# A change to a kernel

A Trainium2 kernel in raw Bass. Each change is traced through the code before it is run; then its result is given, and at the end why.

## The inputs

From the reference program:

~~~python
D_MODEL = 1024
BATCH = 1
SEQ = 512
DEPTH = 1
CHUNK = 64
CONV_WIDTH = D_MODEL // 2
CONV_GROUPS = 8
CONV_K = 3
ATTN_HEADS = 8
HEAD_DIM = 64
ATTN_WIDTH = ATTN_HEADS * HEAD_DIM
N_BRANCH = 2
Q_BLOCK = 128
FFN_HIDDEN = 2816
FFN_CONV_K = 3
EPS = 1e-6
IN_SPLITS = (CONV_WIDTH, CONV_WIDTH, CONV_WIDTH, ATTN_WIDTH, ATTN_WIDTH, ATTN_WIDTH, ATTN_HEADS, N_BRANCH * D_MODEL)
IN_WIDTH = sum(IN_SPLITS)
DEPTH_2 = 2
N_META = 16
N_MIXERS = 2
EXPAND = 2
D_INNER = EXPAND * D_MODEL
RMS_EPS = 1e-6
N_RWKV_LAYERS = (DEPTH_2 + 1) // 2
N_MLA_LAYERS = DEPTH_2 // 2
RWKV_HEAD = 64
RWKV_HEADS = D_INNER // RWKV_HEAD
DECAY_LORA = 64
AAA_LORA = 64
RWKV_WIDTHS = (D_INNER, D_INNER, D_INNER, D_INNER, DECAY_LORA, AAA_LORA)
N_LERP = len(RWKV_WIDTHS)
RWKV_IN = sum(RWKV_WIDTHS)
GN_EPS = 64e-5
MLA_HEADS = 16
QK_NOPE = 128
QK_ROPE = 64
V_HEAD = 128
Q_LORA = 512
KV_LORA = 256
MLA_IN = Q_LORA + KV_LORA + QK_ROPE + D_INNER
ROPE_THETA = 10000.0
_drawn_inputs = setup_inputs
def setup_inputs(seed=0):
    out = dict(first_inputs(seed))
    for name, value in second_inputs(seed + 1).items():
        if name != "x":
            out[name + "_2"] = value
    return out
def setup_inputs(seed=0):
    import zlib
    import numpy as np
    out = dict(_drawn_inputs(seed))
    spreads = {}
    factors = {'b_gate': 5.887,
     'rwkv_k_k_2': 3.159,
     'rwkv_ln_w_2': 3.003,
     'mla_q_norm_2': 5.014,
     'mla_kv_norm_2': 3.589,
     'rwkv_ln_b_2': 3.854}
    for name, (base, spread) in spreads.items():
        noise = np.random.default_rng([zlib.crc32(name.encode()), seed]).standard_normal(out[name].shape)
        drawn = base * np.exp(spread * noise) if base else spread * noise
        out[name] = __import__('jax').numpy.asarray(drawn.astype(out[name].dtype))
    for name, factor in factors.items():
        out[name] = (out[name] * factor).astype(out[name].dtype)
    return out
~~~

## The kernel

This version passes the check below. Parts that the changes do not touch are left out, as marked.

~~~python
import itertools
import math
from contextlib import ExitStack
import numpy as np
import concourse.bass as bass
from concourse import mybir
F32 = mybir.dt.float32
F32R = mybir.dt.float32r
BF16 = mybir.dt.bfloat16
ALU = mybir.AluOpType
ACT = mybir.ActivationFunctionType
AX_X = mybir.AxisListType.X
AX_XY = mybir.AxisListType.XY
P = 128
# ... lines 15 to 31 left out
C = 64
# ... lines 33 to 36 left out
MH = 16
# ... lines 38 to 50 left out
ROWS_USED = [sum(n for _, n in rows) for rows in ROWS]
# ... lines 52 to 57 left out
def program(nc, io, out):
    with ExitStack() as base:
# ... lines 60 to 64 left out
        def region(kb):
            at = [int((kb + PARTS_KB) * 1024)]
            def put(name, shape, dt=F32):
                size = 4
                for n in shape[1:]:
                    size *= n
                with ExitStack() as room:
                    if at[0]:
                        room.enter_context(nc.sbuf_tensor(f"below_{name}", [P, at[0] // 4], F32))
                    buf = room.enter_context(nc.sbuf_tensor(name, shape, dt))
                at[0] += -(-size // 64) * 64
                put.end = at[0] / 1024 - PARTS_KB
                return buf
            return put
# ... lines 79 to 91 left out
        put = region(-PARTS_KB)
# ... lines 93 to 103 left out
        def load_unit(sp, u, s, src, first=False):
            if not first:
                sp.wait_ge(split_ready, u - 1)
            _, k, n = src.shape
# ... lines 108 to 142 left out
        class Norm:
            def __init__(self, x, tiles, halves, width, gain, bank, kb, slots=2, r=None):
                n = norms_before[0]
                put = region(kb)
# ... lines 147 to 233 left out
        low = region(0)
# ... lines 235 to 237 left out
        at_hi = low("at_hi", [P, 4, T1], F32R)
        at_lo = low("at_lo", [P, 4, T1], F32R)
        h_hi = low("h_hi", [P, KD, T1], F32R)
        h_lo = low("h_lo", [P, KD, T1], F32R)
        v_rows = low("v_rows", [P, QB, 512])
        decay = low("decay", [P, T1], F32R)
        q_main, q_bias = (low(n, [P, 2, T1], F32R) for n in ("q_main", "q_bias"))
        k_main, k_bias = (low(n, [P, 2, T1], F32R) for n in ("k_main", "k_bias"))
        a_p, a_pT = (low(n, [P, 2, T1]) for n in ("a_p", "a_pT"))
        cc = low("cc", [P, T1])
        cprod = low("cprod", [P, T1 + 2])
        cu = low("cu", [P, 2, T1])
        cz = low("cz", [P, T1])
        head_col = low("head_col", [P, HEADS1])
        a_nm, a_sum, a_rs = (low(n, [P, 2]) for n in ("a_nm", "a_sum", "a_rs"))
        x_ss = low("x_ss", [P, 3, QB + 1])
        assert low.end <= 151, low.end
        put = region(0)
        x_rows = put("x_rows", [P, QB, D])
        x_sq = put("x_sq", [P, D])
        p_rows = put("p_rows", [P, 3, P])
        x_diag = put("x_diag", [P, QB + 1, P])
        meta_rows = put("meta_rows", [N_META, D])
        fl = region(48)("fl", [P, 7, T1])
        put = region(96)
        mix_hi = put("mix_hi", [P, KD, T1], F32R)
        mix_lo = put("mix_lo", [P, KD, T1], F32R)
        m_t = region(64)("m_t", [P, 3, T1])
        put = region(0)
        act_hi = put("act_hi", [P, KF, T1], F32R)
        act_lo = put("act_lo", [P, KF, T1], F32R)
        h2_hi = put("h2_hi", [P, KD, T1], F32R)
        h2_lo = put("h2_lo", [P, KD, T1], F32R)
        up_raw = put("up_raw", [P, 4, T1 + 2])
        up_c = put("up_c", [P, 2, 3, T1])
        up_silu = put("up_silu", [P, T1])
        up_prod = put("up_prod", [P, 2, T1])
        assert put.end <= 147, put.end
        xg_hi, xg_lo = region(28)("xg_hi", [P, KD, T1], F32R), region(72)("xg_lo", [P, KD, T1], F32R)
        norm_ffn = Norm(lambda j: xT[:, j, 0:T1], KD, HALVES1, D, lambda j: prm("g_ffn", j), 6, 8, slots=0)
        put = region(0)
        norm_ffn.sq = put("ffn_sq", [P, KD, T1])
        norm_ffn.r, norm_ffn.ln = put("ffn_r", [P, T1]), put("ffn_ln", [P, T1])
        norm_ffn.y = put("ffn_y", [P, 4, T1])
        assert put.end <= 28
        put = region(147.75)
        g_mask = put("g_mask", [P, P])
        lv_mask = put("lv_mask", [P, 6, C])
        ident_2 = put("ident_2", [P, C])
        halves_ones = put("halves_ones", [P, P])
        restart = put("restart", [P, TP])
        u_meta, meta_T = put("u_meta", [P, KD, N_META]), put("meta_T", [P, KD, N_META])
        g_both, g_eps = put("g_both", [P, KD]), put("g_eps", [P, KD])
        ec, ec_c = put("ec", [P, NC_]), put("ec_c", [P, NC_])
        assert put.end <= 155, put.end
        lv_diag = region(25)("lv_diag", [P, 7, C])
        put = region(88)
        lora_w = put("lora_w", [P, KD, P])
        lora_mu = put("lora_mu", [P, KD, P])
        uT = put("uT", [P, KD, 1 + T2])
        dx = put("dx", [P, KD, T2])
        x2T = put("x2T", [P, KD, T1])
        LV_PAD = put.end
        assert LV_PAD <= 145.25
        sq_v = region(112.75)("sq_v", [P, KD, T1])
        put = region(64)
        ln_u, r_u = put("ln_u", [P, T1]), put("r_u", [P, T1])
        ln_f, r_f = xT[:, 5, 0:T1], xT[:, 7, 0:T1]
        put = region(-PARTS_KB)
        mixed = [put(f"mixed_{n}", [P, KD, T2]) for n in "rkvg"]
        KEEP = 46
        assert put.end <= KEEP
        h_kept = nc.dram_tensor("h_kept", [P, KD, T2], F32, kind="Internal").ap()
        w_in = io["w_in"][0]
        w_conv, w_attn = io["w_out_conv"][0], io["w_out_attn"][0]
        w_o = io["w_o"][0]
        w_up = io["w_up"][0]
        w_down = io["w_down"][0].rearrange("(k p) n -> p k n", p=P)
        rw_in = io["rwkv_w_in_2"][0]
        rw_view = rw_in.rearrange("(k p) n -> p k n", p=P)
        raw_k = [r[:, 0:1024].rearrange("p (k n) -> p k n", k=KD) for r in raw]
        CB, CC, CIN, QC, KC, VC, FC_, GC = 0, 512, 1024, 1536, 2048, 2560, 3072, 3080
        F_ROW = 64
        FROWS = slice(F_ROW, F_ROW + HEADS1)
        IN_UNITS = [("f", 0, 0), ("q", 0, 0), ("k", 0, 0), ("conv", 0, 0)] + [("v", j, 0) for j in range(4)] + [("conv", 0, 1)]
        FIRST_FILL = len(IN_UNITS)
        FILL_KINDS = [
            [[("conv", 0, 2)], [("conv", 1, 0), ("conv", 1, 1)], [("conv", 1, 2), ("conv", 2, 0)], [("q", 1, 0), ("k", 1, 0), ("conv", 2, 1)]],
            [[("conv", 2, 2)], [("conv", 3, 0), ("conv", 3, 1)], [("conv", 3, 2), ("gate", 0, 0)], [("q", 2, 0), ("k", 2, 0), ("gate", 1, 0)]],
            [[("gate", 2, 0)], [("gate", 3, 0), ("gate", 4, 0)], [("gate", 5, 0), ("gate", 6, 0)], [("q", 3, 0), ("k", 3, 0), ("gate", 7, 0)]],
            [[("gate", 8, 0)], [("gate", 9, 0), ("gate", 10, 0)], [("gate", 11, 0), ("gate", 12, 0)],
             [("gate", 13, 0), ("gate", 14, 0), ("gate", 15, 0)]],
        ]
        STEP_FILLS = {}
        for _i in range(4):
            for _b in range(QB):
                STEP_FILLS[_i, _b] = range(len(IN_UNITS), len(IN_UNITS) + len(FILL_KINDS[_i][_b]))
                IN_UNITS += FILL_KINDS[_i][_b]
        U_OUT, U_O, U_UP, U_DOWN = (UNITS[n][0] for n in ("out", "o", "up", "down"))
        assert len(IN_UNITS) == U_OUT
        USES = [sum(1 for n in range(u) if n % 2 == u % 2 and IN_UNITS[n][0] != "v") for u in range(U_OUT)]
        free = [sem(f"free{s}") for s in range(2)]
        x_step = sem("x_step")
        h_mm, h_hi_ev, h_lo_ev = sem("h_mm"), sem("h_hi_ev"), sem("h_lo_ev")
        f_step, v_out, c_step, cz_hi, qk_act = (sem(n) for n in ("f_step", "v_out", "c_step", "cz_hi", "qk_act"))
        a_scores, a_max, a_exp, a_norm = (sem(n) for n in ("a_scores", "a_max", "a_exp", "a_norm"))
        a_turned, a_pt, a_pv = sem("a_turned"), sem("a_pt"), sem("a_pv")
        at_h, at_l = sem("at_h"), sem("at_l")
        m_step = sem("m_step")
        x1_done = sem("x1_done")
        f_added, u_added, v_added = sem("f_added"), sem("u_added"), sem("v_added")
# ... lines 349 to 691 left out
                nc.scalar.activation(xg_hi[:, j, :], xT[:, j, 0:T1], ACT.Copy, scale=prm("g_ffn", j)).then_inc(h_hi_ev, 1)
                nc.scalar.activation(norm_ffn.sq[:, j, :], xT[:, j, 0:T1], ACT.Square).then_inc(sq_ready, 1)
            norm_ffn.act_r(act)
            for j in range(KD):
                act.wait_ge(y_ready, j + 1)
                nc.scalar.activation(h2_hi[:, j, :], norm_ffn.y[:, j % 4, 0:T1], ACT.Copy).then_inc(act_hi_ready, 1)
            for n in range(2 * KF + 4):
                if LATE <= n < 2 * KF:
                    up_out(act, n)
                if n >= 4 and n % 2 == 0:
                    up_silu_of(act, (n - 4) // 2)
                elif n >= 5:
                    up_hi_of(act, (n - 5) // 2)
                if 2 <= n < 2 * KF + 2:
                    up_last_tap(act, n - 2)
            act.wait_ge(s_in, N_IN + 16)
            for j in range(KD):
                for t in range(2):
                    nc.scalar.activation(lora_mu[:, j, 64 * t:64 * t + 64], lora_w[:, j, 64 * t:64 * t + 64], ACT.Copy,
                                         scale=prm("mu", 8 * (4 + t) + j)).then_inc(lora_ev, 1)
            nc.scalar.preload_act_table_set(LOG_EXP)
            for p, m in enumerate(X2_ORDER):
                act.wait_ge(x2_done, p + 1)
                nc.scalar.activation(sq_v[:, m, :], x2T[:, m, :], ACT.Square, scale=g_eps[:, m:m + 1]).then_inc(e_sq, 1)
                nc.scalar.activation(xT[:, m, 0:T1], x2T[:, m, :], ACT.Square).then_inc(e_sq, 1)
            for which, (ln, r) in enumerate(((ln_u[:], r_u[:]), (ln_f, r_f))):
                act.wait_ge(e_sum, which + 1)
                nc.scalar.activation(ln, ps[:, 4 + which, :], ACT.Ln, scale=1.0 / D,
                                     bias=eps_col[:, 4 - 4 * which:5 - 4 * which]).then_inc(e_r, 1)
                act.wait_ge(e_r, 2 * which + 1)
                nc.scalar.activation(r, ln, ACT.Exp, scale=-0.5).then_inc(e_r, 1)
            nc.scalar.preload_act_table_set(SIGMOID)
            act.wait_ge(lo_used, 1)
            halves = wa_in[:].rearrange("p (a b) -> p a b", a=2)
            nc.scalar.activation(halves[0:64], ps[0:64, 2:4, 0:T2 // 2], ACT.Tanh).then_inc(lora_ev, 1)
            nc.scalar.activation(halves[64:128], ps[64:128, 2:4, 0:T2 // 2], ACT.Copy).then_inc(lora_ev, 1)
        def up_out(act, n):
            u = U_UP + n
            act.wait_ge(unit_done, u + 1)
            act.wait_ge(taps, 2 * (n - 4) + 2)
            nc.scalar.activation(up_raw[:, n % 4, 2:2 + T1], ps[:, u % 2, :], ACT.Copy).then_inc(free[u % 2], 1)
        def up_last_tap(act, n):
            s = (U_UP + n) % 2
            act.wait_ge(free[s], FREE_IN[s] + n // 2 + 1)
            if n >= 2:
                act.wait_ge(taps, 2 * (n - 2) + 1)
            nc.scalar.activation(up_c[:, n % 2, 0, :], up_raw[:, n % 4, 2:2 + T1], ACT.Copy,
                                 scale=prm("cf2", n // 2 + KF * (n % 2))).then_inc(up_w2, 1)
        def up_silu_of(act, i):
            act.wait_ge(taps, 4 * i + 2)
            if i:
                act.wait_ge(up_step, i)
            nc.scalar.activation(up_silu[:], up_c[:, 0, 2, :], ACT.Silu).then_inc(up_gate, 1)
        def up_hi_of(act, i):
            act.wait_ge(up_step, i + 1)
            if i == 12:
                act.wait_ge(cst2, CONSTANTS)
            nc.scalar.activation(act_hi[:, i, :], up_prod[:, i % 2, :], ACT.Copy).then_inc(up_hi, 1)
        def unit_dve(dve, u):
            kind, j, part = IN_UNITS[u]
            src, s = ps[:, u % 2, :], u % 2
            if kind == "conv" and part:
                dve.wait_ge(unit_done, u + 1)
            if kind == "conv" and part == 1:
                u_cc = IN_UNITS.index(("conv", j, 0))
                dve.wait_ge(free[u_cc % 2], USES[u_cc] + 1)
                nc.vector.tensor_tensor(cprod[:, 2:2 + T1], cc[:], src, ALU.mult).then_inc(free[s], 1)
            elif kind == "conv" and part == 2:
                dve.wait_ge(c_step, 4 * j + 3)
                nc.vector.tensor_tensor(cz[:], cu[:, 0, :], src, ALU.mult).then_inc(free[s], 1)
                dve.wait_ge(cz_hi, j + 1)
                nc.vector.tensor_tensor(conv_lo[:, j, :], cz[:], conv_hi[:, j, :].bitcast(F32), ALU.subtract).then_inc(c_step, 1)
            elif kind == "q":
                for e in range(2):
                    dve.wait_ge(qk_act, 8 * j + 2 + 2 * e)
                    mv = nc.vector.scalar_tensor_tensor(out=q_main[own1[1 - e], e, :], in0=ps[own1[e], s, :], scalar=HD1 ** -0.5,
                                                        in1=q_main[own1[e], e, :].bitcast(F32), op0=ALU.mult, op1=ALU.subtract)
                mv.then_inc(free[s], 1)
            elif kind == "k":
                dve.wait_ge(unit_done, u + 1)
                for e in range(2):
                    nc.vector.tensor_scalar(k_bias[own1[1 - e], e, :], decay[own1[1 - e], :].bitcast(F32),
                                            head_col[own1[1 - e], 2 * j + e:2 * j + e + 1], None, ALU.mult)
                for e in range(2):
                    dve.wait_ge(qk_act, 8 * j + 6 + 2 * e)
                    mv = nc.vector.tensor_tensor(k_bias[own1[e], e, :], ps[own1[e], s, :], k_main[own1[e], e, :].bitcast(F32),
                                                 ALU.subtract)
                mv.then_inc(free[s], 1)
        def conv_taps(dve, u):
            j, s = IN_UNITS[u][1], u % 2
            dve.wait_ge(free[s], USES[u] + 1)
            nc.vector.tensor_scalar(cu[:, 0, :], cprod[:, 2:2 + T1], prm("cm", 8 + j), None, ALU.mult).then_inc(c_step, 1)
            for k in range(2):
                dve.wait_ge(c_step, 4 * j + 1 + k)
                nc.vector.scalar_tensor_tensor(out=cu[:, 1 - k, :], in0=cprod[:, k:k + T1], scalar=prm("cm", 4 * k + j),
                                               in1=cu[:, k, :], op0=ALU.mult, op1=ALU.add).then_inc(c_step, 1)
        def at_low(dve, i):
            dve.wait_ge(at_h, i + 1)
            nc.vector.tensor_tensor(at_lo[:, i, :], ps[:, 6 + i % 2, :], at_hi[:, i, :].bitcast(F32), ALU.subtract).then_inc(at_l, 1)
        def front_dve(dve):
            dve.wait_ge(x_step, QB + 1)
            nc.vector.tensor_scalar(x_ss[:, 1, :], x_ss[:, 0, :], 1.0 / D, EPS, ALU.mult, ALU.add).then_inc(x_step, 1)
            dve.wait_ge(p_turned, P_TURNED)
            for g in range(3):
                n = ROWS_USED[g]
                nc.vector.tensor_copy(params[:, g * P:g * P + n], ps[:, 0, g * P:g * P + n]).then_inc(p_turned, 1)
            dve.wait_ge(x_step, X_ROOT)
            for t in range(QB + 1):
                nc.vector.tensor_scalar(x_diag[:, t, :], ident[:], x_ss[:, 2, t:t + 1], None, ALU.mult).then_inc(x_step, 1)
            dve.wait_ge(p_turned, P_COPIED)
            nc.vector.tensor_scalar(prm("b_gate", 0, 16), prm("b_gate", 0, 16), 0.5, None, ALU.mult).then_inc(p_turned, 1)
# ... lines 803 to 828 left out
            nc.vector.tensor_tensor(u_meta[:], ps[:, 6, 0:KD * N_META].rearrange("p (k n) -> p k n", k=KD),
                                    prm("pre", 0, KD).unsqueeze(2).to_broadcast([P, KD, N_META]), ALU.mult).then_inc(meta_step, 1)
            unit_dve(dve, 8)
            for i in range(4):
                for b in range(QB):
                    x, n = QB * i + b, (b + 1) * P
                    for h in range(2):
                        dve.wait_ge(a_scores, 2 * x + h + 1)
                        nc.vector.tensor_reduce(a_nm[:, h:h + 1], ps[:, 2 + h, 0:n], AX_X, ALU.max, negate=True).then_inc(a_max, 1)
                    dve.wait_ge(a_exp, 2 * x + 2)
                    nc.vector.reciprocal(a_rs[:], a_sum[:]).then_inc(a_norm, 1)
                    dve.wait_ge(a_norm, 3 * x + 1)
                    for h in range(2):
                        nc.vector.tensor_scalar(a_p[:, h, 0:n], a_p[:, h, 0:n], a_rs[:, h:h + 1], None, ALU.mult).then_inc(a_norm, 1)
                    fills = STEP_FILLS[i, b]
                    if IN_UNITS[fills[0]][0::2] == ("conv", 2):
                        conv_taps(dve, IN_UNITS.index(("conv", IN_UNITS[fills[0]][1], 1)))
                    unit_dve(dve, fills[0])
                    if b == 0 and i:
                        at_low(dve, i - 1)
                    if x:
                        dve.wait_ge(a_pv, x)
                    for h in range(2):
                        dve.wait_ge(a_turned, 2 * x + h + 1)
                        nc.vector.tensor_copy(a_pT[:, h, 0:n], ps[:, 4 + h, 0:n]).then_inc(a_pt, 1)
                    for u in fills[1:]:
                        unit_dve(dve, u)
            at_low(dve, 3)
            for m in range(8):
                dve.wait_ge(unit_done, U_OUT + m + 1)
                if m:
                    dve.wait_ge(m_step, 4 * m)
                for e, bank in enumerate(out_banks(m)):
                    nc.vector.scalar_tensor_tensor(out=m_t[:, e, :], in0=gates[:, 8 * e + m, :], scalar=1.0, in1=ps[:, bank, :],
                                                   op0=ALU.add, op1=ALU.mult).then_inc(m_step, 1)
                dve.wait_ge(m_step, 4 * m + 2)
                nc.vector.tensor_tensor(m_t[:, 2, :], m_t[:, 0, :], m_t[:, 1, :], ALU.add).then_inc(m_step, 1)
                dve.wait_ge(at_h, 4 + m + 1)
                nc.vector.scalar_tensor_tensor(out=mix_lo[:, m, :], in0=m_t[:, 2, :], scalar=0.5, in1=mix_hi[:, m, :].bitcast(F32),
                                               op0=ALU.mult, op1=ALU.subtract).then_inc(m_step, 1)
            for m in range(8):
                dve.wait_ge(unit_done, U_O + m + 1)
                nc.vector.tensor_tensor(xT[:, m, 0:T1], xT[:, m, 0:T1], ps[:, 4 + m % 2, :], ALU.add).then_inc(x1_done, 1)
                if m >= 2:
                    ffn_add(dve, m - 1)
                xg_low(dve, m)
            nc.vector.memset(up_raw[:, :, 0:2], 0.0).then_inc(up_lo, 1)
            dve.wait_ge(up_lo, 1)
            dve.wait_ge(rs_ready, norm_ffn.n0 + 1)
            late_out(dve, 0)
            for j in range(KD):
                nc.vector.scalar_tensor_tensor(out=norm_ffn.y[:, j % 4, 0:T1], in0=xT[:, j, 0:T1], scalar=prm("g_ffn", j),
# ... lines 881 to 895 stand in the diff
                nc.vector.tensor_tensor(up_prod[:, i % 2, :], up_silu[:], up_c[:, 1, 2, :], ALU.mult).then_inc(up_step, 1)
                if i:
                    up_low(dve, i - 1)
            up_low(dve, KF - 1)
            dve.wait_ge(unit_done, U_DOWN)
            nc.vector.memset(uT[:, :, 0:1], 0.0).then_inc(meta_step, 1)
            nc.vector.tensor_copy(uT[:, :, 1:1 + N_META], u_meta[:]).then_inc(meta_step, 1)
            early_pads(dve)
            for p, m in enumerate(X2_ORDER):
                if m % 4 == 3:
                    dve.wait_ge(unit_done, U_DOWN + KF - 1 + p // 4)
                else:
                    dve.wait_ge(x2_mm, 3 * (p // 4) + m % 4 + 1)
                nc.vector.tensor_tensor(x2T[:, m, :], xT[:, m, 0:T1], ps[:, m, :], ALU.add).then_inc(x2_done, 1)
                if 2 <= p < KD - 1:
                    u_add(dve, p - 1)
            for p in range(1, KD - 1):
                dve.wait_ge(e_sq, 2 * p + 2)
                if p >= 2:
                    dve.wait_ge(v_added, p - 1)
                acc = xT[:, X2_ORDER[0], 0:T1]
                nc.vector.tensor_tensor(acc, acc, xT[:, X2_ORDER[p], 0:T1], ALU.add).then_inc(v_added, 1)
            dve.wait_ge(x2_done, KD)
            dve.wait_ge(meta_step, 6)
            dve.wait_ge(e_r, 2)
            for j in range(KD):
                nc.vector.scalar_tensor_tensor(out=uT[:, j, 1 + N_META:1 + T2], in0=x2T[:, j, :], scalar=g_both[:, j:j + 1],
                                               in1=r_u[:], op0=ALU.mult, op1=ALU.mult).then_inc(dx_ready, 1)
                dve.wait_ge(dx_ready, 2 * j + 1)
                nc.vector.tensor_tensor(dx[:, j, :], uT[:, j, 0:T2], uT[:, j, 1:1 + T2], ALU.subtract).then_inc(dx_ready, 1)
            dve.wait_ge(dx_ready, 2 * KD)
            for t in range(4):
                if t == 2:
                    middle_pads(dve)
                    decay_scan(dve, 0)
                for j in range(KD):
                    nc.vector.scalar_tensor_tensor(out=mixed[t][:, j, :], in0=dx[:, j, :], scalar=prm("mu", 8 * t + j),
                                                   in1=uT[:, j, 1:1 + T2], op0=ALU.mult, op1=ALU.add).then_inc(mx_done, 1)
            dve.wait_ge(e_r, 4)
            for j in range(KD):
                nc.vector.scalar_tensor_tensor(out=x2T[:, j, :], in0=x2T[:, j, :], scalar=prm("g_f", j), in1=r_f,
                                               op0=ALU.mult, op1=ALU.mult).then_inc(mx_done, 1)
            late_pads(dve)
        def u_add(dve, p):
            dve.wait_ge(e_sq, 2 * p + 1)
            if p >= 2:
                dve.wait_ge(u_added, p - 1)
            acc = sq_v[:, X2_ORDER[0], :]
            nc.vector.tensor_tensor(acc, acc, sq_v[:, X2_ORDER[p], :], ALU.add).then_inc(u_added, 1)
        def ffn_add(dve, j):
            dve.wait_ge(sq_ready, j + 1)
            if j >= 2:
                dve.wait_ge(f_added, j - 1)
# ... lines 949 to 957 left out
        def late_out(dve, n):
            u = U_UP + n
            dve.wait_ge(unit_done, u + 1)
            nc.vector.tensor_tensor(up_raw[:, n % 4, 2:2 + T1], ps[:, u % 2, :], norm_ffn.r[:, 0:T1], ALU.mult).then_inc(free[u % 2], 1)
# ... lines 962 to 967 left out
                nc.vector.scalar_tensor_tensor(out=up_c[:, ab, 1 + k, :], in0=up_raw[:, n % 4, 1 - k:1 - k + T1],
                                               scalar=prm(("cf1", "cf0")[k], n // 2 + KF * ab), in1=up_c[:, ab, k, :],
                                               op0=ALU.mult, op1=ALU.add).then_inc(taps, 1)
        def up_low(dve, i):
            dve.wait_ge(up_hi, i + 1)
            nc.vector.tensor_tensor(act_lo[:, i, :], up_prod[:, i % 2, :], act_hi[:, i, :].bitcast(F32), ALU.subtract).then_inc(up_lo, 1)
        def front_pool(pool):
            nc.gpsimd.memset(ident[:], 0.0).then_inc(cst, 1)
            nc.gpsimd.memset(causal[:], 0.0).then_inc(cst, 1)
            for n, value in enumerate((EPS, GN_EPS, 1.0, -0.5, EPS * EPS, 0.5)):
                nc.gpsimd.memset(eps_col[:, n:n + 1], value).then_inc(cst, 1)
            nc.gpsimd.memset(head_col[:], 0.0).then_inc(cst, 1)
            nc.gpsimd.memset(ones[:], 1.0).then_inc(cst, 1)
            nc.gpsimd.memset(x_ss[:, 0, QB:QB + 1], 1.0).then_inc(cst, 1)
            pool.wait_ge(cst, ZEROED)
            nc.gpsimd.affine_select(out=ident[:], in_=ident[:], compare_op=ALU.not_equal, fill=1.0, base=0,
                                    pattern=[[-1, P]], channel_multiplier=1).then_inc(cst, 1)
            pool.wait_ge(cst, IDENT)
            nc.gpsimd.affine_select(out=causal[:], in_=causal[:], compare_op=ALU.is_ge, fill=NEG, base=0,
                                    pattern=[[-1, P]], channel_multiplier=1).then_inc(cst, 1)
            pool.wait_ge(cst, CAUSAL)
            for n, at in enumerate((0, 32, 64, 96)):
                nc.gpsimd.affine_select(out=head_col[:], in_=head_col[:], compare_op=ALU.not_equal, fill=1.0, base=-at,
                                        pattern=[[-1, HEADS1]], channel_multiplier=1).then_inc(cst, 1)
                pool.wait_ge(cst, CAUSAL + n + 1)
            nc.gpsimd.memset(cprod[:, 0:2], 0.0).then_inc(cst, 1)
            nc.gpsimd.memset(decay[:].bitcast(F32), 0.0).then_inc(cst, 1)
            pool.wait_ge(cst, HEADS + 2)
            nc.gpsimd.memset(fl[FROWS, 6, :], 1.0).then_inc(cst, 1)
            for e in range(2):
                pool.wait_ge(cst, HEADS + 3 + e)
                nc.gpsimd.memset(q_bias[own1[1 - e], e, :].bitcast(F32), 1.0).then_inc(cst, 1)
            pool.wait_ge(cst, PADDED)
            pool.wait_ge(x_step, X_MEAN)
            nc.gpsimd.tensor_tensor(x_ss[:, 2, :], x_ss[:, 1, :], eps_col[:, 3:4].broadcast_to([P, QB + 1]), ALU.pow).then_inc(x_step, 1)
            for u in range(2):
                split_unit(pool, u, u % 2, first=True)
            for u in range(2, U_OUT):
                split_unit(pool, u, u % 2)
            for m in range(8):
                pool.wait_ge(half_in[(U_OUT + m) % 2], 16 * (m // 2 + 1))
                split_unit(pool, U_OUT + m, (U_OUT + m) % 2)
            for u in range(U_O, U_UP):
                split_unit(pool, u, u % 2)
            pool.wait_ge(p_turned, P_COPIED)
            nc.gpsimd.tensor_tensor(g_eps[:], prm("g_f", 0, KD), prm("g_f", 0, KD), ALU.mult).then_inc(cst2, 1)
            pool.wait_ge(cst2, 1)
            nc.gpsimd.tensor_scalar(g_eps[:], g_eps[:], EPS, None, ALU.add).then_inc(cst2, 1)
            pool.wait_ge(cst2, 2)
            nc.gpsimd.tensor_tensor(g_eps[:], g_eps[:], eps_col[:, 5:6].broadcast_to([P, KD]), ALU.pow).then_inc(cst2, 1)
            pool.wait_ge(cst2, 3)
            constants = rwkv_constants(pool)
# ... lines 1020 to 1027 stand in the diff
                split_unit(pool, U_DOWN + q, (U_DOWN + q) % 2)
        def rwkv_constants(pool):
            n = [3]
            def step(ins):
                ins.then_inc(cst2, 1)
                n[0] += 1
                pool.wait_ge(cst2, n[0])
            pool.wait_ge(even_lo_ready, KD)
            step(nc.gpsimd.memset(halves_ones[:], 0.0))
            step(nc.gpsimd.memset(halves_ones[0:64, 0:64], 1.0))
            step(nc.gpsimd.memset(halves_ones[64:128, 64:128], 1.0))
            yield
            step(nc.gpsimd.memset(restart[:], 1.0))
            step(nc.gpsimd.memset(restart[:].rearrange("p (a b) -> p a b", b=C)[:, :, 0:1], 0.0))
            step(nc.gpsimd.memset(g_mask[:], 1.0))
            yield
            for half in (0, C):
                for col, op in ((0, ALU.is_ge), (C, ALU.is_gt)):
                    m = g_mask[half:half + C, col:col + C]
                    step(nc.gpsimd.affine_select(out=m, in_=m, compare_op=op, fill=0.0, base=0,
                                                 pattern=[[1, C]], channel_multiplier=-1))
                    yield
            step(nc.gpsimd.memset(lv_diag[:], 1.0))
            for lv in range(6):
                b = 1 << lv
                for half in (0, C):
# ... lines 1054 to 1063 stand in the diff
            "cf1": io["conv_ffn_w"][0, 1].rearrange("(r c) -> r c", c=P),
            "cf2": io["conv_ffn_w"][0, 2].rearrange("(r c) -> r c", c=P),
            "cm": io["conv_mix_w"][0].rearrange("k (r c) -> (k r) c", c=P),
            "mu": io["rwkv_mu_2"][0].rearrange("k (r c) -> (k r) c", c=P),
            "pre": io["norm_pre_2"].rearrange("k (r c) -> (k r) c", c=P),
            "post": io["norm_post_2"].rearrange("k (r c) -> (k r) c", c=P),
            "g_f": io["norm_f_g"].rearrange("(r c) -> r c", c=P),
        }
        for _name, _arg in [("w0", "rwkv_w0_2"), ("a0", "rwkv_a0_2"), ("qn", "mla_q_norm_2"),
                            ("kvn", "mla_kv_norm_2"), ("g_mix", "norm_mix_g"), ("g_ffn", "norm_ffn_g"),
                            ("k_k", "rwkv_k_k_2"), ("k_a", "rwkv_k_a_2"), ("r_k", "rwkv_r_k_2"),
                            ("ln_w", "rwkv_ln_w_2"), ("ln_b", "rwkv_ln_b_2"), ("b_gate", "b_gate")]:
            PARAM_ROWS[_name] = io[_arg][0].rearrange("(r c) -> r c", c=P)
        N_IN = 16 * (1 + sum(len(r) for r in ROWS))
        def front_sp(sp):
            sp.dma_start(meta_rows[:], io["meta_tokens_2"]).then_inc(s_meta, 16)
            for t in range(QB):
                sp.dma_start(x_rows[:, t, :], io["x"][0, P * t:P * t + P, :]).then_inc(x_land[t], 16)
            for g, rows in enumerate(ROWS):
                at = 0
                for name, n in rows:
                    sp.dma_start(p_rows[at:at + n, g, :], PARAM_ROWS[name]).then_inc(s_in, 16)
                    at += n
            sp.dma_start(b_f[FROWS, :], io["b_f"].rearrange("a h -> h a")).then_inc(s_in, 16)
            for u in range(2):
                load_unit(sp, u, u % 2, in_src(u), first=True)
            for u in range(2, U_OUT):
                load_unit(sp, u, u % 2, in_src(u))
            for m in range(8):
                load_out(sp, m)
            for m in range(8):
                load_unit(sp, U_O + m, (U_O + m) % 2, wcols(w_o, P * m))
            for n in range(2 * KF):
                load_unit(sp, U_UP + n, (U_UP + n) % 2, wcols(w_up, (n // 2) * P + (n % 2) * FFN))
            for q in range(KF):
                j, e = q // 2, 1 - q % 2
                load_unit(sp, U_DOWN + q, (U_DOWN + q) % 2, w_down[:, 2 * j:2 * j + 2, 512 * e:512 * e + 512])
                if q == 2:
                    sp.wait_ge(unit_done, U_DOWN)
                    sp.dma_start(lora_w[:], rw_view[:, :, 4 * DI:4 * DI + P]).then_inc(s_in, 16)
                    sp.wait_ge(meta_step, 4)
                    sp.dma_start(h_kept[:, :, 0:N_META], meta_T[:]).then_inc(s_meta, 16)
            sp.wait_ge(split_ready, U_DOWN + KF)
            for t in range(2):
                sp.dma_start(raw_k[t], rw_view[:, :, DI * t:DI * t + P]).then_inc(rw_landed[t], 16)
        put = region(0)
        z_hi = put("z_hi", [P, PAIRS, T2], F32R)
        z_lo = put("z_lo", [P, PAIRS, T2], F32R)
        Z_END = put.end
        put = region(KEEP)
        r_b, k_b, v_b, g_b, gs_b, ws_b, a_b = (put(f"{n}_b", [P, TP]) for n in ("r", "k", "v", "g", "gs", "ws", "a"))
        lsum, lx, e_in, e_ex, e_neg = (put(f"{n}", [P, TP]) for n in ("lsum", "lx", "e_in", "e_ex", "e_neg"))
        kp, kk_b, sq_b, an_b, rr_b = (put(f"{n}", [P, TP]) for n in ("kp", "kk_b", "sq_b", "an_b", "rr_b"))
# ... lines 1117 to 1134 left out
        lv_pad = region(LV_PAD)("lv_pad", [P, 5, 2, C])
# ... lines 1136 to 1181 left out
        def a_products(pe, i, n):
# ... lines 1183 to 1193 left out
            if kind in "rkvg":
# ... lines 1195 to 1197 left out
                for k in range(KD):
# ... lines 1199 to 1204 left out
                    yield
            else:
# ... lines 1207 to 1215 left out
                yield
# ... lines 1217 to 1225 left out
        def wo_unit(pe, n):
# ... lines 1227 to 1250 left out
            for q, (b, k, banks, start, stop) in enumerate(todo):
                if k >= READY:
                    pe.wait_ge(z_pool, 4 * (k + 1))
                for h in range(2):
# ... lines 1255 to 1259 left out
                    yield
        def pass_pe(pe, i, A, B, Cs):
# ... lines 1262 to 1265 left out
            def fill(k):
                for _ in range(k):
                    next(steps, None)
# ... lines 1269 to 1819 left out
        put = region(67)
        mT = put("mT", [P, KD, T2])
        put = region(0)
        gate = put("gate", [P, MH, T1])
        z2_hi = put("z2_hi", [P, MH, T1], F32R)
        z2_lo = region(0)("z2_lo", [P, MH, T1], F32R)
# ... lines 1826 to 1839 left out
        put = region(121)
# ... lines 1841 to 1843 left out
        put = region(4)
# ... lines 1845 to 1852 left out
        h_rows = region(46)("h_rows", [P, QB, D])
        probT, prob, z_t = xT[:, 0:5, 0:T1], xT[:, 5:7, :], xT[:, 7, 0:T1]
        put = region(64)
        o_tok = put("o_tok", [P, QB, D])
        squares = put("squares", [P, QB, D])
        put = region(121)
# ... lines 1859 to 1896 left out
        FILLS = [("gate", 0), ("gate", 1), ("rope", 0), ("ka", 0), ("qn", 0), ("kb", 0), ("gate", 2)]
# ... lines 1898 to 1902 left out
        FILL_BANK = [6, 4, 5, 6, 4, 5, 6] + [BANK_OF[kind] for kind, _ in FILLS[7:]]
        BANK_BEFORE = [max((m for m in range(n) if FILL_BANK[m] == FILL_BANK[n]), default=None) for n in range(len(FILLS))]
        BY_ACT = [kind != "gate" for kind, _ in FILLS]
        BY_DVE = [kind in ("rope", "ka", "qn", "kb") for kind, _ in FILLS]
        ACT_AFTER = list(itertools.accumulate(int(b) for b in BY_ACT))
        DVE_AFTER = list(itertools.accumulate(int(b) for b in BY_DVE))
        MM_AFTER = list(itertools.accumulate(int(kind not in ("gate", "kb")) for kind, _ in FILLS))
# ... lines 1910 to 2011 left out
        def filled(eng, n):
            kind, _ = FILLS[n]
# ... lines 2014 to 2051 left out
        def low_out(dve, item):
            kind, _ = item
# ... lines 2054 to 2076 left out
        def rope_parts(dve, h):
            e, p = h % 2, h // 2
            hi_rows, lo_rows = rope_rows(e), rope_rows(1 - e)
            dve.wait_ge(q_step, 6 * p + 2 + 2 * e)
            nc.vector.tensor_copy(qr[hi_rows, e, :], q_rot[hi_rows, :]).then_inc(q_step, 1)
            dve.wait_ge(q_step, 6 * p + 3 + 2 * e)
            nc.vector.tensor_tensor(qr[lo_rows, e, :], q_rot[hi_rows, :], qr[hi_rows, e, :].bitcast(F32), ALU.subtract).then_inc(q_step, 1)
# ... lines 2084 to 2204 left out
                if h or t >= 2:
                    act.wait_ge(pt_mm, 4 * h + max(t - 1, 0))
                dst = prob[:, t % 2, 0:keys(t)]
                if t == QB - 1:
                    dst = dst.rearrange("p (a b) -> p a b", a=2)
                nc.scalar.activation(dst, scores_of(t), ACT.Exp, bias=nmax[:, t % 2:t % 2 + 1],
                                     accum_out=psum_r[:, t % 2:t % 2 + 1]).then_inc(sc_exp, 1)
                if t == 1 and h + 2 < MH:
                    gate_silu(act, h + 2)
                if t:
                    for item in slots[t - 1]:
                        fill_out(act, item)
        def gated(dve, h):
            dve.wait_ge(oo_mm, h + 1)
            dve.wait_ge(gate_ev, h + 1)
            if h:
                dve.wait_ge(zl_ev, h)
            nc.vector.tensor_tensor(z_t, ps[:, 7, :], gate[:, h, :], ALU.mult).then_inc(zt_ev, 1)
            dve.wait_ge(zt_ev, h + 1)
            nc.vector.tensor_copy(z2_hi[:, h, :], z_t).then_inc(zh_ev, 1)
        def head_dve(dve, h):
            def maximum(t):
                dve.wait_ge(sc_mm, 4 * h + t + 1)
                if h or t >= 2:
                    dve.wait_ge(sc_exp, 4 * h + max(t - 1, 0))
                nc.vector.tensor_reduce(nmax[:, t % 2:t % 2 + 1], scores_of(t), AX_X if t < QB - 1 else AX_XY, ALU.max,
                                        negate=True).then_inc(sc_max, 1)
            def normalise(t):
                dve.wait_ge(sc_exp, 4 * h + t + 1)
                nc.vector.reciprocal(prec[:, t % 2:t % 2 + 1], psum_r[:, t % 2:t % 2 + 1]).then_inc(sc_rec, 1)
                dve.wait_ge(sc_rec, 4 * h + t + 1)
                p = prob[:, t % 2, 0:keys(t)]
                nc.vector.tensor_scalar(p, p, prec[:, t % 2:t % 2 + 1], None, ALU.mult).then_inc(sc_norm, 1)
            def turned_out(t):
                dve.wait_ge(pt_mm, 4 * h + t + 1)
                if h:
                    dve.wait_ge(oo_mm, h)
                bank, at = spill_cols(t)
                nc.vector.tensor_copy(probT[0:N_META, t + 1, P * t + P - 32:P * t + P], ps[0:N_META, bank, at])
                nc.vector.tensor_copy(probT[:, 0:t + 1, P * t:P * t + P],
                                      ps[:, turn_bank(t), 0:P * (t + 1)].rearrange("p (a b) -> p a b", b=P)).then_inc(pt_ev, 1)
            turns = h % 2 == 1 and h < MH - 1
            maximum(0)
            maximum(1)
            if h:
                gated(dve, h - 1)
            normalise(0)
            turned_out(0)
            maximum(2)
            normalise(1)
            turned_out(1)
            if turns:
# ... lines 2257 to 2262 stand in the diff
            if h + 1 < MH:
                low_out(dve, ("qn", h + 1))
# ... lines 2265 to 2272 stand in the diff
            if turns:
                rope_parts(dve, h + 2)
        def z_low(pool, h):
            pool.wait_ge(zt_ev, h + 1)
            pool.wait_ge(zh_ev, h + 1)
            nc.gpsimd.tensor_tensor(z2_lo[:, h, :], z_t, z2_hi[:, h, :].bitcast(F32), ALU.subtract).then_inc(zl_ev, 1)
            pool.wait_ge(zl_ev, h + 1)
        with nc.Block() as block:
            @block.sync
            def _(sp):
                front_sp(sp)
                load_wa(sp, 0)
                for i in range(PAIRS + 2):
                    pass_sp(sp, i, i < PAIRS, 1 <= i <= PAIRS, i >= 2)
                for n in range(5, 11):
                    wo_load(sp, n)
                sp.wait_ge(z_pool, 4 * PAIRS)
                sp.wait_ge(s_meta, 32)
                sp.dma_start(xT[:], h_kept).then_inc(s_h, 16)
                for n in range(11, 18):
                    wo_load(sp, n)
                for n in range(4):
                    load_in(sp, n)
                sp.wait_ge(h_added, KD)
                for half in range(2):
                    sp.dma_start(cos_t[ROPE * half:ROPE * half + ROPE, :], io["rope_cos"]).then_inc(s_tab, 16)
                    sp.dma_start(sin_t[ROPE * half:ROPE * half + ROPE, :], io["rope_sin"]).then_inc(s_tab, 16)
                sp.wait_ge(x_copied, 2 * KD)
                sp.dma_start(h_rows_kept, h_rows[:]).then_inc(s_h, 16)
                for n in range(4, 7):
                    load_in(sp, n)
                for unit in MLA_UNITS:
                    load_mla(sp, unit)
                for k in range(2):
                    load_out_rows(sp, k)
                sp.wait_ge(unit_done, UNIT_AT["gate", MH - 1] + 1)
                sp.wait_ge(s_h, 48)
                sp.dma_start(h_fin[:], h_rows_kept).then_inc(s_h, 16)
                sp.dma_start(post_row[:], io["norm_post_2"][1].partition_broadcast(P)).then_inc(s_h, 16)
                for k in range(2, MH):
                    load_out_rows(sp, k)
                for t in range(QB):
                    for half in range(2):
                        sp.wait_ge(o_ev, 2 * t + half + 1)
                        sp.dma_start(out[0, P * t:P * t + P, 512 * half:512 * half + 512],
                                     o_tok[:, t, 512 * half:512 * half + 512]).then_inc(s_out, 16)
                sp.wait_ge(s_zk, 16 * READY)
                sp.wait_ge(s_out, 32 * QB)
            @block.gpsimd
            def _(pool):
                front_pool(pool)
                pool.wait_ge(pads, MIDDLE_PADS)
# ... lines 2325 to 2349 left out
            def _(pe):
# ... lines 2351 to 2353 left out
                for n in range(7, 18):
                    for _ in wo_unit(pe, n):
# ... lines 2356 to 2406 left out
            def _(act):
# ... lines 2408 to 2444 left out
            def _(dve):
# ... lines 2446 to 2520 left out
                for h in range(2):
                    rope_parts(dve, h)
# ... lines 2523 to 2561 left out
~~~

## The check

Each version is built for the chip and then run in the instruction-level simulator with its race detector on. The run must end, and the outputs must be finite and agree with the reference within bounds. A version can fail by a data race, a semaphore race, a deadlock, NaN or inf, wrong values, a read of memory that it has not written, or a refusal by the build. The simulator fills memory that was never written with NaN and refuses most reads of bytes that still belong to an earlier tile.

## Change 1, to the kernel above

~~~diff
--- before.py
+++ after.py
@@ -881,15 +881,12 @@
                                                in1=norm_ffn.r[:, 0:T1], op0=ALU.mult, op1=ALU.mult).then_inc(y_ready, 1)
                 if j:
                     h2_low(dve, j - 1)
-                if j == 4:
-                    late_out(dve, 1)
+                if j in (2, 3):
+                    late_out(dve, j - 1)
             h2_low(dve, 7)
+            late_out(dve, 3)
             for i in range(KF):
-                if i == 0:
-                    late_out(dve, 2)
                 up_taps(dve, 2 * i)
-                if i == 0:
-                    late_out(dve, 3)
                 up_taps(dve, 2 * i + 1)
                 dve.wait_ge(up_gate, i + 1)
                 dve.wait_ge(taps, 4 * i + 4)
@@ -1020,8 +1017,7 @@
             for n in range(2 * KF):
                 split_unit(pool, U_UP + n, (U_UP + n) % 2)
                 if n >= 8:
-                    for _ in range(3):
-                        next(constants, None)
+                    next(constants, None)
             for _ in constants:
                 pass
             for q in range(KF):
@@ -1054,10 +1050,12 @@
                     m = lv_diag[half:half + C, lv, :].rearrange("p (a b) -> p a b", b=b)
                     step(nc.gpsimd.affine_select(out=m, in_=m, compare_op=ALU.is_ge, fill=0.0, base=0,
                                                  pattern=[[-b, C // b], [0, b]], channel_multiplier=1))
+                    yield
                     step(nc.gpsimd.affine_select(out=m, in_=m, compare_op=ALU.is_ge, fill=0.0, base=b - 1,
                                                  pattern=[[b, C // b], [0, b]], channel_multiplier=-1))
                     yield
             step(nc.gpsimd.tensor_tensor(lv_mask[:], lv_diag[:, 1:7, :], lv_diag[:, 0:6, :], ALU.subtract))
+            yield
             step(nc.gpsimd.tensor_tensor(ident_2[:], ident[:, 0:C], ident[:, C:P], ALU.add))
         PARAM_ROWS = {
             "cf0": io["conv_ffn_w"][0, 0].rearrange("(r c) -> r c", c=P),
@@ -2257,6 +2255,8 @@
                 rope_turned(dve, h // 2 + 1)
             maximum(3)
             normalise(2)
+            if turns:
+                rope_parts(dve, h + 1)
             if h + 1 < MH:
                 low_out(dve, ("ka", h + 1))
             normalise(3)
@@ -2265,8 +2265,6 @@
             turned_out(2)
             if h + 1 < MH:
                 low_out(dve, ("kb", h + 1))
-            if turns:
-                rope_parts(dve, h + 1)
             turned_out(3)
             if h + 3 < MH:
                 gate_out(dve, h + 3)
~~~

### Trace

1. The hunks.
 - Hunk 1 (DVE): `late_out(1)` moves from j == 4 to j == 2, `late_out(2)` to j == 3, and `late_out(3)` to before `up_taps(0)`. It touches `up_raw`, PSUM banks 0 and 1, `free`, `unit_done`.
 - Hunk 2 (Pool): after each up unit n >= 8, one `next(constants, None)` replaces three. It touches the timing of `cst2`.
 - Hunk 3 (`rwkv_constants`): two more `yield`s, one between the two level selects and one after `lv_mask`. Instructions are unchanged.
 - Hunks 4 and 5 (`head_dve`): for odd h, `rope_parts(dve, h + 1)` moves from after `kb` to after `normalise(2)`. It touches `qr`, `q_rot`, `q_step`.

2. Hunk 1, operands. `late_out(n)` writes `up_raw[:, n % 4, 2:2 + T1]` from `ps[:, u % 2, :]` times `norm_ffn.r`. Is `r` ready? `dve.wait_ge(rs_ready, norm_ffn.n0 + 1)` precedes even `late_out(0)`. Do the bytes of `up_raw` still have readers? In bytes, act_hi and act_lo end at 2*45056 = 90112, h2_hi and h2_lo at 122880, and up_raw runs 122880 to 131104. `mix_lo` starts at 112 KiB and ends at 128 KiB, so its upper part is shared. PE reads it in the U_O units, and DVE has waited `unit_done` up to U_O + 8 before the `up_raw` memset. That wait closes it for all four slots.

3. Hunk 1, order. Can the early `late_out(2)` wait on something DVE makes later? It needs unit U_UP + 2 done; that unit uses bank 0, which `late_out(0)` has freed. Unit 3 uses bank 1, freed by `late_out(1)`. All four results are multiplied by `r` afterwards, so their operand is the unnormalised `xg`, whose low halves come from `xg_low` in the earlier m loop. The PE lines for these units are left out, but nothing printed ties units 1 to 3 to `h2`. The order of `free` increments remains 0, 1, 2, 3.

4. Hunk 1, readers. `up_last_tap(act, n)` waits `FREE_IN[s] + n // 2 + 1` before it reads `up_raw`, so earlier increments only let it start sooner. `up_out(act, 4)` reuses slot 0 after `taps` >= 2, meaning `up_taps(0)` has finished. DVE reaches `up_taps(0)` after `late_out(3)`, whose unit needs nothing from the taps in any printed line. No cycle appears in this hunk.

5. Hunks 2 and 3, what the generator yields. KF = 2816 / 128 = 22, so n runs 0 to 43. Per `next`:
 - call 1: three `halves_ones` steps; call 2: two `restart` steps and the `g_mask` memset;
 - calls 3 to 6: four `g_mask` selects;
 - call 7: the `lv_diag` memset and the first level select; calls 8 to 30: the other 23 of the 6 * 2 * 2 = 24 level selects;
 - call 31: `lv_mask`; call 32: `ident_2`, then exhaustion.

 `cst2` starts at 3, so it reads 6, 9, 13 after calls 1, 2, 6; 15 after call 7; 15 + (c - 7) after call c up to 30, hence 38 at call 30, 39 after `lv_mask` and 40 at the end. Call c comes after the split of unit n = c + 7, so `lv_mask` is issued after unit 38's split and `ident_2` after unit 39's. Before the change, 18 yields taken three at a time ended at n = 14.

6. Who waits on that? `up_hi_of(act, i)` has `if i == 12: act.wait_ge(cst2, CONSTANTS)`. The value of CONSTANTS is left out. Its role can be fixed from the addresses: `lv_diag` is at 25 KiB and takes 7 * 64 * 4 = 1792 bytes, while `act_hi[:, 12, :]` is 24 to 26 KiB. The wait therefore protects `lv_diag` until `lv_mask` has read it, which needs at least 39; the total is 40.

7. Where ACT meets it. In `for n in range(2 * KF + 4)`, odd n >= 5 calls `up_hi_of(act, (n - 5) // 2)`, and i = 12 gives n = 29. At n = 29 ACT has issued `up_out(29)`, then waits for `cst2`. `up_out(30)` and everything later follow on the same engine. The Trainium skill's PSUM page states that the ScalarE queue is strict FIFO, so ACT cannot pass the wait.

8. How far can the others run with ACT there? After `up_out(28)` and `up_out(29)` banks 0 and 1 are free, so PE can do units 30 and 31. Unit 32 writes bank 0 again and must have unit 30 copied out by `up_out(30)`, the printed increment of `free[u % 2]`; that is behind the ACT wait. PE stops after unit 31.

9. How far does Pool get? `split_unit(pool, U_UP + n, (U_UP + n) % 2)` alternates two weight slots. Its body is left out, yet slot n % 2 holds the operands of unit n - 2, so the split of unit n must come after PE has finished unit n - 2. With units through 31 done, the splits of 32 and 33 can be made and that of 34 cannot, because unit 32 has not run. Pool's last `next` is then for n = 33, call 26, with `cst2` = 15 + 19 = 34.

10. Does 34 satisfy the wait? At least 39 is required. Pool waits for PE unit 32, PE waits for `free[0]` from `up_out(30)`, and ACT waits at n = 29 for `cst2`, which only Pool raises. `for _ in constants: pass` would drain the generator, but it stands after the whole n loop. DVE cannot break the ring either: at i = 13 it needs ACT's tap on unit 27, and that comes after the blocked wait. The ring is closed on every schedule.

11. Would the former rate have avoided it? With three calls per unit the last step fell at n = 14, whose split needs only unit 12, and ACT evacuates units up to 29 before its wait. So the slower rate is what closes the ring. The extra yields alone, at three per unit, would finish 32 calls by n = 18.

12. Hunks 4 and 5, briefly. For h = 1, `rope_parts(dve, 2)` has p = 1, e = 0 and waits `q_step` >= 8. `rope_turned(dve, h // 2 + 1)` is called for pair 1 earlier in the same head; its body is left out. Relative order of `rope_parts(h + 1)` before `rope_parts(h + 2)` is kept, so the counts 6p + 3 to 6p + 6 arrive as before. Slot e = 0 of `qr` was last used by head h - 1, whose scores DVE has already reduced. No fault is visible, and the run would not reach this code.

13. Weighing. Hunk 1 and the rope move look sound on the printed lines. The fault is the slow drain of `constants`: `cst2` stops near 34 while ACT wants the full count at `act_hi` row 12. It does not depend on timing, since each link is an in-order engine waiting on another. Among the unseen parts are the value of CONSTANTS and the slot wait in `split_unit`; both are constrained by the memory they protect. The forecast is that the run stops with Pool, PE and ACT waiting on each other, before any output is written.

Verdict before the run: it deadlocks (chance of passing: 4 in 100).

### Result

The version deadlocked.

~~~text
DeadlockException: Deadlock detected!
simulate(): machine quiescent with 43 timeline(s) still parked — deadlock:
  core 0 I-1615: parked on SemWait { wait: SyncWait { sync_type: semaphore, id: 107, ant_name: Some("unit_done"), wait_mode: sem_ge_imm, wait_value: Some(90), wait_reg: None }, receive_overhead_ns: 8 }
  core 0 I-21065: parked on SemWait { wait: SyncWait { sync_type: semaphore, id: 163, ant_name: Some("cst2"), wait_mode: sem_ge_imm, wait_value: Some(40), wait_reg: None }, receive_overhead_ns: 8 }
  core 0 I-24621: parked on SemWait { wait: SyncWait { sync_type: semaphore, id: 152, ant_name: Some("up_w2"), wait_mode: sem_ge_imm, wait_value: Some(28), wait_reg: None }, receive_overhead_ns: 7 }
  core 0 I-271: parked on SemWait { wait: SyncWait { sync_type: semaphore, id: 106, ant_name: Some("split_ready"), wait_mode: sem_ge_imm, wait_value: Some(92), wait_reg: None }, receive_overhead_ns: 0 }
  core 0 I-6190: parked on SemWait { wait: SyncWait { sync_type: semaphore, id: 128, ant_name: Some("free1"), wait_mode: sem_ge_imm, wait_value: Some(34), wait_reg: None }, receive_overhead_ns: 29 }
[cut]
~~~

## Trying a fix

Steps 8 to 10 found it: Pool awaits unit_done 90, that is U_UP + 32 with U_UP = 57; that unit needs free1 34 (odd bank, not step 8's bank 0); ACT awaits cst2 40, and up_w2 28 sits behind ACT. The constants must finish by n = 33.

~~~diff
--- before.py
+++ after.py
@@ -1018,5 +1018,6 @@
                 split_unit(pool, U_UP + n, (U_UP + n) % 2)
                 if n >= 8:
-                    next(constants, None)
+                    for _ in range(2):
+                        next(constants, None)
             for _ in constants:
                 pass
~~~

Two calls per unit from n = 8 bring call 32, the ident_2 step, at n = 23, so cst2 reaches 40 ten units before Pool can stall at 34. The first call stays at n = 8, and the finer yields and moved DVE work stay. The main risk is the moved rope_parts, which the deadlock hid and whose producers are partly left out; its order and counts look sound. Chance of passing: 88 in 100.

The patched version passed the check.

The run confirms that the deadlock is gone; the patched version was not run on a chip. The patch cures the fault: two calls per unit give up part of the slower rate, and step 11's three calls would also do. The forecast's "ten units before Pool can stall at 34" is eleven, 23 to 34. That Pool owns the parked wait on `unit_done` and PE the one on `free1` is inferred, because the lines that make those waits are left out. No run tested the `rope_parts` move alone.

## Why change 1 failed

The deciding rule is a cycle of semaphore waits on in-order engines: a wait must not need increments that another queue issues only after passing a stall which that same wait causes. It comes from the code and message; the ScalarE FIFO is from the skill page.

The passing kernel had the same wait, but its faster generator had raised every increment long before ACT arrived.

A chip would hang too (not run).

The trace in hindsight. Steps 5 to 10 decided it, and the cause is right. False words:
- Step 3, "that unit uses bank 0, which `late_out(0)` has freed": U_UP + 2 is 59, bank 1, which `late_out(0)`, with u = 57, does free. Unit 3 is u = 60, bank 0, freed by `late_out(1)`.
- Step 8, "Unit 32 writes bank 0 again", and step 10, "`free[0]`": 89 is odd, so bank 1 and `free[1]`.
- Step 9, "slot n % 2": the slot is `(U_UP + n) % 2`, and U_UP is odd, so it is the other one. The distance of two units between uses of a slot stands.

The result settles CONSTANTS as 40 and fits the slot wait in `split_unit`, both inferred in steps 6 and 9 because their lines are left out. Step 3's claim about units 1 to 3 also rested on left-out PE lines; the patched version keeps those early `late_out` calls and passed.

To carry over. When background work on one in-order queue is spread more thinly between steps of a pipeline, count how far it gets before the pipeline stalls at the wait for its last increment, and compare that with the wait's value.
